# A change to a kernel

A Trainium2 kernel in Tile for eight cores. Each change is traced through the code before it is run; then its result is given, and at the end why.

## The inputs

From the reference program:

~~~python
D_MODEL = 2048
BATCH = 1
SEQ = 256
DEPTH = 1
GLA_HEADS = 4
GLA_DK = D_MODEL // 16
GLA_DV = D_MODEL // 8
GLA_GATE_RANK = 16
GLA_GATE_TAU = 16.0
GLA_CHUNK = 64
CONV_WIDTH = 4
NSA_HEADS = 8
NSA_KV_HEADS = 2
NSA_GROUP = NSA_HEADS // NSA_KV_HEADS
NSA_HEAD_DIM = 128
CMP_BLOCK = 32
CMP_STRIDE = 16
CMP_HIDDEN = 128
SEL_BLOCK = 64
SEL_TOPK = 16
WINDOW = 512
Q_BLOCK = 128
D_FF = -(-8 * D_MODEL // (3 * 256)) * 256
EPS = 1e-6
NEG = -1e30
GLA_QK = GLA_HEADS * GLA_DK
GLA_VW = GLA_HEADS * GLA_DV
GLA_QKV = 2 * GLA_QK + GLA_VW
NSA_QW = NSA_HEADS * NSA_HEAD_DIM
NSA_KVW = NSA_KV_HEADS * NSA_HEAD_DIM
MIX_WIDTH = GLA_VW + NSA_QW
PROJ_SIZES = (GLA_QKV, GLA_GATE_RANK, GLA_VW, NSA_QW, NSA_KVW, NSA_KVW, NSA_KVW, NSA_KVW, NSA_KVW, NSA_KVW, 3 * NSA_HEADS)
PROJ_WIDTH = sum(PROJ_SIZES)
kernel_name = 'hybrid_gla_nsa_block'
_drawn_inputs = setup_float32
def setup_float32(seed: int = 0) -> dict:
    key = jax.random.key(0)
    ks = jax.random.split(key, 22)
    def dense(k, shape, fan_in):
        return jax.random.normal(k, shape, jnp.float32) * fan_in ** -0.5
    def gain(k, d):
        return 1.0 + 0.02 * jax.random.normal(k, (DEPTH, d), jnp.float32)
    dh = NSA_HEAD_DIM
    return {
        'x': jax.random.normal(ks[0], (BATCH, SEQ, D_MODEL), jnp.float32),
        'attn_norm_g': gain(ks[1], D_MODEL),
        'w_in': dense(ks[2], (DEPTH, D_MODEL, PROJ_WIDTH), D_MODEL),
        'gla_conv_w': dense(ks[3], (DEPTH, CONV_WIDTH, GLA_QKV), CONV_WIDTH),
        'gla_gate_w2': dense(ks[4], (DEPTH, GLA_GATE_RANK, GLA_QK), GLA_GATE_RANK),
        'gla_gate_b': 0.02 * jax.random.normal(ks[5], (DEPTH, GLA_QK), jnp.float32),
        'gla_norm_g': gain(ks[6], GLA_DV),
        'nsa_q_norm_g': gain(ks[7], dh),
        'nsa_kc_norm_g': gain(ks[8], dh),
        'nsa_ks_norm_g': gain(ks[9], dh),
        'nsa_kw_norm_g': gain(ks[10], dh),
        'cmp_k_pos': 0.1 * jax.random.normal(ks[11], (DEPTH, CMP_BLOCK, dh), jnp.float32),
        'cmp_k_w1': dense(ks[12], (DEPTH, CMP_BLOCK * dh, CMP_HIDDEN), CMP_BLOCK * dh),
        'cmp_k_w2': dense(ks[13], (DEPTH, CMP_HIDDEN, dh), CMP_HIDDEN),
        'cmp_v_pos': 0.1 * jax.random.normal(ks[14], (DEPTH, CMP_BLOCK, dh), jnp.float32),
        'cmp_v_w1': dense(ks[15], (DEPTH, CMP_BLOCK * dh, CMP_HIDDEN), CMP_BLOCK * dh),
        'cmp_v_w2': dense(ks[16], (DEPTH, CMP_HIDDEN, dh), CMP_HIDDEN),
        'w_out': dense(ks[17], (DEPTH, MIX_WIDTH, D_MODEL), MIX_WIDTH),
        'ffn_norm_g': gain(ks[18], D_MODEL),
        'w_gate': dense(ks[19], (DEPTH, D_MODEL, D_FF), D_MODEL),
        'w_up': dense(ks[20], (DEPTH, D_MODEL, D_FF), D_MODEL),
        'w_down': dense(ks[21], (DEPTH, D_FF, D_MODEL), D_FF),
    }
def setup_float32(seed=0):
    import zlib
    import numpy as np
    out = dict(_drawn_inputs(seed))
    spreads = {}
    factors = {'attn_norm_g': 4.508,
     'gla_gate_w2': 4.034,
     'gla_gate_b': 187.674,
     'gla_norm_g': 6.426,
     'nsa_q_norm_g': 8.0,
     'nsa_kc_norm_g': 200.0,
     'nsa_ks_norm_g': 8.0,
     'nsa_kw_norm_g': 8.0,
     'cmp_k_pos': 8.0,
     'ffn_norm_g': 13.061,
     'cmp_v_pos': 8.0}
    for name, (base, spread) in spreads.items():
        noise = np.random.default_rng([zlib.crc32(name.encode()), seed]).standard_normal(out[name].shape)
        drawn = base * np.exp(spread * noise) if base else spread * noise
        out[name] = __import__('jax').numpy.asarray(drawn.astype(out[name].dtype))
    for name, factor in factors.items():
        out[name] = (out[name] * factor).astype(out[name].dtype)
    return out
def setup_inputs():
    return {k: jnp.asarray(v).astype(jnp.bfloat16) for k, v in setup_float32(0).items()}
~~~

## The kernel

This version passes the check below. Parts that the changes do not touch are left out, as marked.

~~~python
from contextlib import ExitStack
import concourse.bass as bass
from concourse import mybir
from concourse.masks import make_identity
F32 = mybir.dt.float32
F16 = mybir.dt.float16
BF = mybir.dt.bfloat16
A = mybir.ActivationFunctionType
OP = mybir.AluOpType
AX = mybir.AxisListType
ALL8 = ("core_a", "core_b", "hbm")
GROUPS = [list(range(8))]
EPS = 1e-6
NEG = -1e30
FF = 704
CHUNKS = ((0, 384), (384, 320))
def input_shard_spec():
    return {
        "w_out": (None, None, ALL8),
        "w_gate": (None, None, ALL8),
        "w_up": (None, None, ALL8),
# ... lines 22 to 24 left out
def kernel(tc, ins, outs):
    nc = tc.nc
    out = outs[0]
    x = ins["x"][0]
    w_in = ins["w_in"][0]
    pid = nc.partition_id()
    with (
        tc.tile_pool(name="sb", bufs=1) as sb,
        ExitStack() as early,
        tc.manual_schedule(engines={mybir.EngineType.SP, mybir.EngineType.PE}),
        tc.tile_pool(name="ps", bufs=8, space=bass.MemoryType.PSUM) as pp,
    ):
        def bank(shape, dtype=F32, name="bk"):
# ... lines 38 to 45 stand in the diff
        recv_m = [sb.tile([128, 8, 256], BF, name=f"recv_m{i}") for i in range(2)]
        send_g = [sb.tile([128, 129], F32, name=f"send_g{i}") for i in range(2)]
        recv_g = [sb.tile([128, 8, 129], F32, name=f"recv_g{i}") for i in range(2)]
        recvs = [recv_kv, recv_h, *recv_d, *recv_m, *recv_g]
        h32 = [sb.tile([128, 256], F32, name=f"h32{i}") for i in range(2)]
        rf = [sb.tile([128, 1], F32, name=f"rf{i}") for i in range(2)]
        rowT = sb.tile([128, 18], F32, name="rowT")
        wo = sb.tile([128, 16, 256], BF, name="wo")
        xm = sb.tile([128, 2, 256], BF, name="xm")
        wg = sb.tile([128, 16, FF], BF, name="wg")
        wu = sb.tile([128, 16, FF], BF, name="wu")
        id_bf = sb.tile([128, 128], BF, name="id_bf")
        id_f = sb.tile([128, 128], F32, name="id_f")
        ones_bf = sb.tile([128, 1], BF, name="ones_bf")
        hTs = [sb.tile([128, 2, 128], F32, name=f"hT{i}") for i in range(2)]
        sqhs = [sb.tile([128, 2, 128], BF, name=f"sqh{i}") for i in range(2)]
        mhalf = sb.tile([128, 4], F32, name="mhalf")
        ea = early.enter_context(tc.tile_pool(name="ea", bufs=1))
        wk = early.enter_context(tc.tile_pool(name="wk", bufs=2))
        xt = ea.tile([128, 2, 2048], BF, name="xt")
        for i in range(2):
            nc.sync.dma_start(out=xt[:, i, :], in_=x[i * 128:(i + 1) * 128, :])
        rows = ea.tile([18, 128], BF, name="rows")
        nc.scalar.dma_start(out=rows[0:16, :], in_=ins["attn_norm_g"][0].rearrange("(k p) -> k p", p=128))
        nc.scalar.dma_start(out=rows[16:18, :], in_=ins["ffn_norm_g"][0].rearrange("(k p) -> k p", p=128))
        make_identity(nc, id_bf[:])
        id_h = ea.tile([128, 128], F16, name="id_h")
# ... lines 73 to 91 stand in the diff
                in_=w_in[:, src0].rearrange("(k p) n -> p k n", p=128),
            )
        def rsqrt_mean(dst, src, n):
# ... lines 95 to 100 stand in the diff
        for i in range(2):
# ... lines 102 to 122 stand in the diff
                    )
                else:
                    for a in range(4):
                        k = 4 * kk + a
                        nc.scalar.activation(nT[:, k, i * 128:(i + 1) * 128], pb[:, a, :], A.Copy, scale=rowT[:, k:k + 1])
        def proj_T(dst, c0, m):
            for k in range(16):
                nc.tensor.matmul(dst, w[:, k, c0:c0 + m], nT[:, k, :], start=k == 0, stop=k == 15)
        def proj(dst, i, c0, n):
            for k in range(16):
                nc.tensor.matmul(dst, nT[:, k, i * 128:(i + 1) * 128], w[:, k, c0:c0 + n], start=k == 0, stop=k == 15)
        with tc.collective(replica_groups=GROUPS, shared_outs=[r[:] for r in recvs], sems=6) as cc:
            s_kv, s_h, s_m0, s_m1, s_g0, s_g1 = cc.sems
            s_m, s_g = (s_m0, s_m1), (s_g0, s_g1)
            def gather(s, dst, src):
                n = cc.remote_dma_broadcast_einops(dst[:], src[:], remote_sem=s, repeat="R p f -> S p R f")
                cc.wait_inc(s, n, acquire=[dst[:]])
            def scatter(s, dst, src):
                n = cc.remote_dma_broadcast_einops(dst[:], src[:], remote_sem=s, rearrange="R P S F -> S P R F")
                cc.wait_inc(s, n, acquire=[dst[:]])
            with tc.If(pid < 4) as arm:
                h = nc.s_assert_within(pid, 0, 3, skip_runtime_bounds_check_because="this arm runs on cores 0 to 3 only")
                gather(s_kv, recv_d[0], send_d)
                gather(s_h, recv_d[1], send_d)
                load_cols(0, 256, bass.ds(h * 256 + 2064, 256))
                load_cols(256, 16, slice(2048, 2064))
                load_cols(272, 128, bass.ds(h * 128 + 512, 128))
                gw2 = ea.tile([16, 128], BF, name="gw2")
                nc.sync.dma_start(out=gw2[:], in_=ins["gla_gate_w2"][0][:, bass.ds(h * 128, 128)])
                rows2 = ea.tile([17, 128], BF, name="rows2")
                cw = ins["gla_conv_w"][0]
                for c, c0 in enumerate((h * 128, h * 128 + 512, h * 256 + 1024, h * 256 + 1152)):
                    nc.sync.dma_start(out=rows2[4 * c:4 * c + 4, :], in_=cw[:, bass.ds(c0, 128)])
                nc.sync.dma_start(out=rows2[16:17, :], in_=ins["gla_gate_b"][0:1, bass.ds(h * 128, 128)])
                load_cols(400, 128, bass.ds(h * 128, 128))
# ... lines 158 to 163 stand in the diff
                    out=tri[:], in_=tri[:], pattern=[[1, 128]], compare_op=OP.is_ge, fill=0.0, base=0, channel_multiplier=-1
                )
                st = ea.tile([128, 384], BF, name="st")
                nc.gpsimd.memset(st[:], 0.0)
                ke = ea.tile([128, 8, 256], BF, name="ke")
                nc.gpsimd.memset(ke[:], 0.0)
                kx = ea.tile([128, 8, 256], BF, name="kx")
                row2T = ea.tile([128, 17], F32, name="row2T")
                lrT = ea.tile([16, 256], F16, name="lrT")
                lr = ea.tile([128, 2, 16], F16, name="lr")
                uq = [ea.tile([128, 256], F16, name=f"uq{c}") for c in range(4)]
                diag = ea.tile([128, 16, 128], F16, name="diag")
# ... lines 176 to 179 left out
                pog = [bank([128, 272]) for _ in range(2)]
# ... lines 181 to 183 left out
                p2 = bank([128, 17], BF)
                nc.tensor.transpose(p2[:], rows2[:], id_bf[0:17, 0:17])
                nc.vector.tensor_copy(row2T[:], p2[:])
                def project(c, c0):
                    pq = bank([128, 256])
                    proj_T(pq[:], c0, 128)
                    nc.vector.tensor_copy(uq[c][:], pq[:])
                def conv_silu(c):
                    for t in range(4):
                        jj = 4 * c + t
                        nc.gpsimd.tensor_scalar(diag[:, jj, :], id_h[:], row2T[:, jj:jj + 1], None, OP.mult)
                    pv = bank([128, 256])
# ... lines 196 to 198 left out
                    th = wk.tile([128, 256], F32, name="th")
                    nc.scalar.activation(th[:], pv[:], A.Tanh, scale=0.5)
                    nc.vector.scalar_tensor_tensor(qk[:, c, :], th[:], 1.0, pv[:], OP.add, OP.mult)
                plr = bank([16, 256], F16)
                for i in range(2):
                    nc.tensor.transpose(plr[:, i * 128:(i + 1) * 128], lr[:, i, :], id_h[:])
                nc.vector.tensor_copy(lrT[:], plr[:])
                project(1, 272)
                pz = bank([128, 256])
                nc.tensor.matmul(pz[:], gw2[:], lrT[:], start=True, stop=True)
                za = wk.tile([128, 256], F32, name="za")
                zm = wk.tile([128, 256], F32, name="zm")
                nc.scalar.activation(za[:], pz[:], A.Abs, bias=row2T[:, 16:17])
                nc.vector.tensor_scalar(zm[:], pz[:], row2T[:, 16:17], 0.0, OP.add, OP.min)
                nc.scalar.activation(za[:], za[:], A.Exp, scale=-1.0)
                nc.scalar.activation(za[:], za[:], A.Ln, bias=1.0)
                nc.vector.tensor_tensor_scan(Bc[:], zm[:], za[:], 0.0, OP.add, OP.subtract)
                refs = wk.tile([128, 8], F32, name="refs")
                nc.vector.tensor_scalar(refs[:], Bc[:, 15::32], 1.0 / 16, None, OP.mult)
                qx = wk.tile([128, 256], F32, name="qx")
                bq = wk.tile([128, 256], F32, name="bq")
# ... lines 220 to 225 left out
                for r in range(8):
                    n = 32 * (r + 1)
                    nc.scalar.activation(kx[:, r, 0:n], Bc[:, 0:n], A.Exp, scale=-1.0 / 16, bias=refs[:, r:r + 1])
                nc.scalar.activation(qx[:], bq[:], A.Exp, scale=1.0 / 16)
                nc.vector.tensor_scalar(qx[:], qx[:], 1e30, 128 ** -0.5 / 8, OP.min, OP.mult)
                project(0, 400)
                conv_silu(1)
                for r in range(8):
                    n = 32 * (r + 1)
                    nc.vector.scalar_tensor_tensor(
                        ke[:, r, 0:n], kx[:, r, 0:n], 1e30, qk[:, 1, 0:n], OP.min, OP.mult
# ... lines 237 to 239 left out
                nc.vector.tensor_tensor(qt[:], qx[:], qk[:, 0, :], OP.mult)
                project(3, 656)
                conv_silu(2)
                pst = bank([128, 384])
# ... lines 244 to 250 left out
                nc.scalar.copy(st[:, 128:256], pst[:, 128:256])
                nc.vector.copy_predicated(st[:, 256:384], tri[:].bitcast(mybir.dt.uint32), pst[:, 256:384])
                sgs = []
                for i in range(2):
                    sg = wk.tile([128, 256], F32, name="sg")
                    nc.scalar.activation(sg[:], pog[i][:, 0:256], A.Tanh, scale=0.5)
                    nc.vector.scalar_tensor_tensor(sg[:], sg[:], 1.0, pog[i][:, 0:256], OP.add, OP.mult)
                    nc.vector.scalar_tensor_tensor(sg[:], sg[:], 0.5, gnb[:], OP.mult, OP.mult)
                    sgs.append(sg)
                conv_silu(3)
                pvs = [bank([128, 256], BF) for _ in range(2)]
                for c in range(2):
                    for i in range(2):
                        nc.tensor.transpose(pvs[i][:, c * 128:(c + 1) * 128], qk[:, 2 + c, i * 128:(i + 1) * 128], id_bf[:])
# ... lines 265 to 267 left out
                for i in range(2):
                    po = bank([128, 256])
# ... lines 270 to 274 left out
                    jk = wk.tile([128, 256], F32, name="jk")
                    rs = wk.tile([128, 1], F32, name="rs")
                    nc.scalar.activation(jk[:], po[:], A.Square, scale=1.0 / 16, accum_out=rs[:])
                    rsqrt_mean(rs[:], rs[:], 1)
                    mx = wk.tile([128, 256], BF, name="mx")
                    nc.vector.scalar_tensor_tensor(mx[:], po[:], rs[:], sgs[i][:], OP.mult, OP.mult)
                    mxs.append(mx)
                for i in range(2):
                    pm = bank([128, 256], BF)
                    for c in range(2):
                        nc.tensor.transpose(pm[:, c * 128:(c + 1) * 128], mxs[i][:, c * 128:(c + 1) * 128], id_bf[:])
                    nc.scalar.copy(send_m[i][:], pm[:])
                    gather(s_m[i], recv_m[i], send_m[i])
# ... lines 288 to 320 stand in the diff
                    out=mcaus[:], in_=mcaus[:], pattern=[[-1, 128]], compare_op=OP.is_ge, fill=NEG, base=0, channel_multiplier=1
                )
                mcmp = ea.tile([128, 2, 2, 15], BF, name="mcmp")
                nc.gpsimd.memset(mcmp[:], 0.0)
                nc.gpsimd.affine_select(
                    out=mcmp[:], in_=mcmp[:], pattern=[[128, 2], [0, 2], [-16, 15]], compare_op=OP.is_ge, fill=NEG, base=-31,
                    channel_multiplier=1,
                )
                valid = ea.tile([128, 2], F32, name="valid")
                nc.gpsimd.memset(valid[:], 1.0)
# ... lines 331 to 414 stand in the diff
                    S = 128 * (i + 1)
                    ps_ = bank([128, 2, S])
                    for a in range(2):
                        nc.tensor.matmul(ps_[:, a, :], qT[:, i, hh, :], kT[:, a, 0:S], start=True, stop=False)
# ... lines 419 to 453 stand in the diff
                    ppt = bank([128, 2, S], BF)
                    for a in range(2):
                        for s in range(i + 1):
                            nc.tensor.transpose(
                                ppt[:, a, s * 128:(s + 1) * 128], prs[i, hh][:, a, s * 128:(s + 1) * 128], id_bf[:]
                            )
                    prT = ea.tile([128, 2, S], BF, name=f"prT{i}{hh}")
                    if n % 2:
                        nc.scalar.copy(prT[:], ppt[:])
# ... lines 463 to 473 stand in the diff
                sc = wk.tile([128, 2, 2, 15], F32, name="sc")
                mx4 = wk.tile([128, 4], F32, name="mx4")
# ... lines 476 to 482 stand in the diff
                nc.vector.tensor_reduce(sm4[:], sc4, AX.X, OP.add)
                nc.vector.reciprocal(sm4[:], sm4[:])
                nc.vector.tensor_tensor(
                    sm4[:].rearrange("p (i h) -> p i h", h=2), sm4[:].rearrange("p (i h) -> p i h", h=2), gate3[:, :, 0::3], OP.mult
                )
                nc.vector.tensor_tensor(pcb[:], sc4, sm4[:].unsqueeze(2).to_broadcast([128, 4, 15]), OP.mult)
                poms = {}
                for i, hh in units:
                    po = poms[i, hh] = bank([128, 128])
                    for a in range(2):
                        for s in range(i + 1):
                            nc.tensor.matmul(
                                po[:], kvs[:, 2 * a + 1, s, :], prTs[i, hh][:, a, s * 128:(s + 1) * 128],
                                start=a == 0 and s == 0, stop=False,
                            )
                for i in range(2):
                    ppc = bank([15, 2, 128], BF)
                    for hh in range(2):
                        nc.tensor.transpose(ppc[:, hh, :], pcb[:, 2 * i + hh, :], id_bf[:])
                    pcT = wk.tile([15, 2, 128], BF, name="pcT")
                    nc.vector.tensor_copy(pcT[:], ppc[:])
                    for hh in range(2):
                        nc.tensor.matmul(poms[i, hh][:], vc[:], pcT[:, hh, :], start=False, stop=True)
# ... lines 506 to 542 stand in the diff
            send_o = [la.tile([128, 256], BF, name=f"send_o{i}") for i in range(2)]
            recv_o = [la.tile([128, 8, 256], BF, name=f"recv_o{i}") for i in range(2)]
            for i in range(2):
                nc.vector.memset(send_f[i][1][64:128, 256:384], 0.0)
            wd = la.tile([128, 8, 6, 256], BF, name="wd")
            wdn = ins["w_down"][0].rearrange("(r f) n -> f r n", r=8)
            for m in range(5):
                track(nc.sync.dma_start(out=wd[:, :, m, :], in_=wdn[m * 128:m * 128 + 128]))
            track(nc.sync.dma_start(out=wd[0:64, :, 5, :], in_=wdn[640:704]))
            recvs = [*recv_f[0], *recv_f[1], *recv_o]
            with tc.collective(replica_groups=GROUPS, shared_outs=[r[:] for r in recvs], sems=len(recvs)) as cc:
                sems = list(cc.sems)
                def exchange(dst, src):
                    s = sems.pop(0)
                    n = cc.remote_dma_broadcast_einops(dst[:], src[:], remote_sem=s, repeat="R p f -> S p R f")
                    cc.wait_inc(s, n, acquire=[dst[:]])
                for i in range(2):
                    nc.vector.tensor_reduce(
                        rf[i][:], recv_g[i][:, :, 128:129].rearrange("p r o -> p o r"), AX.X, OP.add
                    )
                    rsqrt_mean(rf[i][:], rf[i][:], 1)
                def finish(i, c, hd):
                    n = CHUNKS[c][1]
                    phd = bank([128, 3, 128], BF)
                    for m in range(3):
                        mw = min(128, n - 128 * m)
                        nc.tensor.transpose(phd[0:mw, m, :], hd[:, m * 128:m * 128 + mw], id_bf[:])
# ... lines 570 to 575 left out
                    exchange(recv_f[i][c], send_f[i][c])
                def h_rows(i):
                    pht = bank([128, 256])
                    for c in range(2):
                        nc.tensor.transpose(pht[:, c * 128:(c + 1) * 128], hTs[i][:, c, :], id_f[:])
                    nc.scalar.copy(h32[i][:], pht[:])
                pds = [None, None]
                def down(i, ks):
                    if pds[i] is None:
                        pds[i] = bank([128, 256], name=f"pd{i}")
                    for n in ks:
                        c, r, m = n // 24, n // 3 % 8, n % 3
                        mm = 3 * c + m
                        kw = 64 if mm == 5 else 128
                        nc.tensor.matmul(
                            pds[i][:], recv_f[i][c][0:kw, r, m * 128:m * 128 + 128], wd[0:kw, r, mm, :],
# ... lines 592 to 594 left out
                for i in range(2):
                    for c, (c0, n) in enumerate(CHUNKS):
                        pg = bank([128, n])
                        pu = bank([128, n])
# ... lines 599 to 623 left out
~~~

## The check

Each version is built for the chip and then run in the instruction-level simulator with its race detector on. The run must end, and the outputs must be finite and agree with the reference within bounds. A version can fail by a data race, a semaphore race, a deadlock, NaN or inf, wrong values, a read of memory that it has not written, or a refusal by the build. The simulator fills memory that was never written with NaN and refuses most reads of bytes that still belong to an earlier tile. Tile gives a tile its slot at its first write; tiles of one tag take their slots in the order in which the code first writes them, while other ready work may be reordered; a deadlock over slots is found when the kernel is built.

## Change 1, to the kernel above

~~~diff
--- before.py
+++ after.py
@@ -38,8 +38,8 @@
             return pp.tile(shape, dtype, name=name, tag="bk")
         send_kv = sb.tile([128, 8, 256], F16, name="send_kv")
         recv_kv = sb.tile([128, 8, 256], F16, name="recv_kv")
-        send_h = sb.tile([128, 8, 15], F32, name="send_h")
-        recv_h = sb.tile([128, 8, 15], F32, name="recv_h")
+        send_h = sb.tile([128, 30], F16, name="send_h")
+        recv_h = sb.tile([128, 8, 30], F16, name="recv_h")
         send_d = sb.tile([128, 4], F32, name="send_d")
         recv_d = [sb.tile([128, 8, 4], F32, name=f"recv_d{i}") for i in range(2)]
         send_m = [sb.tile([128, 256], BF, name=f"send_m{i}") for i in range(2)]
@@ -73,19 +73,33 @@
         nc.vector.memset(mhalf[:], -0.5)
         warm = ea.tile([128, 4], F32, name="warm")
         nc.scalar.activation(warm[:], mhalf[:], A.Exp)
-        nc.vector.tensor_copy(id_h[:], id_bf[:])
+        nc.gpsimd.tensor_copy(id_h[:], id_bf[:])
         nc.vector.tensor_copy(id_f[:], id_bf[:])
         nc.vector.memset(ones_bf[:], 1.0)
         nc.vector.memset(send_d[:], 0.0)
         w = ea.tile([128, 16, 792], BF, name="w")
+        SYNC = mybir.DependencyInfo(mybir.DependencyClass.Sync, mybir.DependencyReason.DATA)
         chain = []
-        def track(d):
+        def track(d, *after):
+            if len(chain) > 2:
+                tc.add_manual_dep(d.ins, chain[-3].ins.name, SYNC, reason="bounded prefetch depth")
+            for one in after:
+                tc.add_manual_dep(d.ins, one.ins.name, SYNC, reason="the exchange goes first")
             chain.append(d)
-            if len(chain) > 3:
-                tc.add_manual_dep(
-                    d.ins, chain[-4].ins.name, mybir.DependencyInfo(mybir.DependencyClass.Sync, mybir.DependencyReason.DATA),
-                    reason="bounded prefetch depth",
-                )
+        def load_ffn(c, qr, *after):
+            c0, n = CHUNKS[c]
+            for dst, nm in ((wg, "w_gate"), (wu, "w_up")):
+                track(nc.sync.dma_start(
+                    out=dst[:, qr * 4:qr * 4 + 4, c0:c0 + n],
+                    in_=ins[nm][0][qr * 512:qr * 512 + 512, c0:c0 + n].rearrange("(k p) n -> p k n", p=128),
+                ), *after)
+        def load_out():
+            track(nc.sync.dma_start(out=wo[:], in_=ins["w_out"][0].rearrange("(k p) n -> p k n", p=128)))
+            track(nc.sync.dma_start(out=xm[:], in_=x[:, bass.ds(pid * 256, 256)].rearrange("(i p) n -> p i n", p=128)))
+        def keep_warm(n):
+            pw = bank([128, 128])
+            for _ in range(n):
+                nc.tensor.matmul(pw[:], id_bf[:], id_bf[:], start=True, stop=True)
         def load_cols(dst0, n, src0):
             nc.sync.dma_start(
                 out=w[:, :, dst0:dst0 + n],
@@ -95,6 +109,7 @@
             nc.vector.tensor_scalar(dst, src, 1.0 / n, EPS, OP.mult, OP.add)
             nc.gpsimd.tensor_tensor(dst, dst, mhalf[0:dst.shape[0], 0:dst.shape[1]], OP.pow)
         nT = ea.tile([128, 16, 256], F16, name="nT")
+        keep_warm(24)
         pt = bank([128, 18], BF)
         nc.tensor.transpose(pt[:], rows[:], id_bf[0:18, 0:18])
         nc.vector.tensor_copy(rowT[:], pt[:])
@@ -102,21 +117,27 @@
             ssq = ea.tile([128, 2], F32, name=f"ssq{i}")
             jka = ea.tile([128, 1024], BF, name=f"jka{i}")
             jkb = ea.tile([128, 1024], BF, name=f"jkb{i}")
-            nc.scalar.activation(jka[:], xt[:, i, 0:1024], A.Square, scale=2048 ** -0.5, accum_out=ssq[:, 0:1])
-            nc.vector.scalar_tensor_tensor(
-                jkb[:], xt[:, i, 1024:2048], 1.0 / 2048, xt[:, i, 1024:2048], OP.mult, OP.mult, accum_out=ssq[:, 1:2]
-            )
+            if i == 0:
+                nc.scalar.activation(jka[:], xt[:, i, 0:1024], A.Square, scale=2048 ** -0.5, accum_out=ssq[:, 0:1])
+                nc.vector.scalar_tensor_tensor(
+                    jkb[:], xt[:, i, 1024:2048], 1.0 / 2048, xt[:, i, 1024:2048], OP.mult, OP.mult, accum_out=ssq[:, 1:2]
+                )
+            else:
+                nc.vector.scalar_tensor_tensor(
+                    jkb[:], xt[:, i, 1024:2048], 1.0 / 2048, xt[:, i, 1024:2048], OP.mult, OP.mult, accum_out=ssq[:, 1:2]
+                )
+                nc.scalar.activation(jka[:], xt[:, i, 0:1024], A.Square, scale=2048 ** -0.5, accum_out=ssq[:, 0:1])
             rstd = ea.tile([128, 1], F32, name=f"rstd{i}")
             nc.vector.scalar_tensor_tensor(rstd[:], ssq[:, 0:1], EPS, ssq[:, 1:2], OP.add, OP.add)
             nc.gpsimd.tensor_tensor(rstd[:], rstd[:], mhalf[:, 0:1], OP.pow)
             dg = ea.tile([128, 128], F16, name=f"dg{i}")
-            nc.vector.tensor_scalar(dg[:], id_h[:], rstd[:], None, OP.mult)
+            nc.gpsimd.tensor_scalar(dg[:], id_h[:], rstd[:], None, OP.mult)
             for kk in range(4):
                 pb = bank([128, 4, 128])
                 for a in range(4):
                     k = 4 * kk + a
                     nc.tensor.matmul(pb[:, a, :], xt[:, i, k * 128:(k + 1) * 128], dg[:], start=True, stop=True)
-                if kk % 2 == 0:
+                if kk % 2 == 0 or (i == 1 and kk == 3):
                     nc.vector.tensor_tensor(
                         nT[:, 4 * kk:4 * kk + 4, i * 128:(i + 1) * 128], pb[:],
                         rowT[:, 4 * kk:4 * kk + 4].unsqueeze(2).to_broadcast([128, 4, 128]), OP.mult,
@@ -158,6 +179,9 @@
                 load_cols(528, 256, bass.ds(h * 256 + 1024, 256))
                 gnb = ea.tile([128, 256], BF, name="gnb")
                 nc.sync.dma_start(out=gnb[:], in_=ins["gla_norm_g"][0:1, :].to_broadcast([128, 256]))
+                load_out()
+                for qr in range(4):
+                    load_ffn(0, qr)
                 tri = ea.tile([128, 128], F32, name="tri")
                 nc.gpsimd.memset(tri[:], 1.0)
                 nc.gpsimd.affine_select(
@@ -288,33 +312,41 @@
             with arm.Else():
                 j = nc.s_assert_within(pid, 4, 7, skip_runtime_bounds_check_because="this arm runs on cores 4 to 7 only") - 4
                 kv = j // 2
-                par = j % 2
-                w1 = ea.tile([128, 16, 128], BF, name="w1")
-                w2 = ea.tile([128, 2, 128], BF, name="w2")
-                rows3 = ea.tile([20, 128], BF, name="rows3")
-                row3T = ea.tile([128, 20], F32, name="row3T")
+                w1 = ea.tile([128, 16, 256], BF, name="w1")
+                w2 = ea.tile([128, 128], BF, name="w2")
+                rows3 = ea.tile([4, 128], BF, name="rows3")
+                rowsp = ea.tile([16, 256], BF, name="rowsp")
+                row3T = ea.tile([128, 4], F32, name="row3T")
+                posT = ea.tile([128, 2, 16], F16, name="posT")
                 qa = ea.tile([128, 2, 262], F32, name="qa")
-                qa_n = ea.tile([128, 2, 2, 128], F16, name="qa_n")
+                qh = ea.tile([128, 2, 256], F16, name="qh")
                 gate3 = ea.tile([128, 2, 6], F32, name="gate3")
+                for n, nm in enumerate(("nsa_q_norm_g", "nsa_kc_norm_g", "nsa_ks_norm_g", "nsa_kw_norm_g")):
+                    nc.gpsimd.dma_start(out=rows3[n:n + 1, :], in_=ins[nm][0:1, :])
                 load_cols(0, 256, bass.ds(j * 256 + 4624, 256))
                 load_cols(256, 256, bass.ds(j * 256 + 3088, 256))
                 load_cols(512, 6, bass.ds(j * 6 + 5648, 6))
-                load_cols(520, 256, bass.ds(kv * 256 + 4112, 256))
-                for n, (nm, isk) in enumerate((("k", pid < 6), ("v", pid >= 6))):
+                load_cols(520, 128, bass.ds(j * 128 + 4112, 128))
+                for nm, mine in (("k", pid < 6), ("v", pid >= 6)):
                     nc.sync.dma_start(
-                        out=w1[:],
-                        in_=ins[f"cmp_{nm}_w1"][0][bass.ds(par * 2048, 2048), :].rearrange("(p d) n -> d p n", d=128),
-                        cond=isk,
-                    )
+                        out=w1[:], in_=ins[f"cmp_{nm}_w1"][0].rearrange("(g p e) n -> p g (e n)", p=128, e=2), cond=mine
+                    )
+                for nm, mine in (("k", pid < 6), ("v", pid >= 6)):
                     nc.sync.dma_start(
-                        out=rows3[0:16, :], in_=ins[f"cmp_{nm}_pos"][0][bass.ds(par * 16, 16), :], cond=isk
-                    )
-                for n, nm in enumerate(("nsa_q_norm_g", "nsa_kc_norm_g", "nsa_ks_norm_g", "nsa_kw_norm_g")):
-                    nc.sync.dma_start(out=rows3[16 + n:17 + n, :], in_=ins[nm][0:1, :])
-                for n, nm in enumerate(("k", "v")):
-                    nc.sync.dma_start(out=w2[:, n, :], in_=ins[f"cmp_{nm}_w2"][0])
+                        out=rowsp[:], in_=ins[f"cmp_{nm}_pos"][0].rearrange("(g u) d -> g (u d)", u=2), cond=mine
+                    )
+                    nc.sync.dma_start(out=w2[:], in_=ins[f"cmp_{nm}_w2"][0], cond=mine)
+                load_out()
+                load_ffn(0, 0)
+                pw4 = ea.tile([128, 4, 4], F32, name="pw4")
+                nc.vector.memset(pw4[:], 0.0)
+                nc.vector.memset(pw4[:, 0::2, :], -0.5)
+                perm = ea.tile([128, 2, 2, 128], F16, name="perm")
+                nc.vector.memset(perm[:], 0.0)
+                for e in range(2):
+                    for u in range(2):
+                        nc.vector.tensor_copy(perm[:, e, u, u * 64:u * 64 + 64], id_h[:, e::2])
                 nc.gpsimd.memset(send_kv[:, 0:4, :], 0.0)
-                nc.gpsimd.memset(send_h[:, 0:4, :], 0.0)
                 mcaus = ea.tile([128, 128], BF, name="mcaus")
                 nc.gpsimd.memset(mcaus[:], 0.0)
                 nc.gpsimd.affine_select(
@@ -331,84 +363,114 @@
                 nc.gpsimd.affine_select(
                     out=valid[:], in_=valid[:], pattern=[[128, 2]], compare_op=OP.is_ge, fill=0.0, base=-31, channel_multiplier=1
                 )
+                rk = wk.tile([128, 2, 2], F32, name="rk")
+                pks = []
                 for i in range(2):
                     pk = bank([128, 256])
                     proj(pk[:], i, 0, 256)
+                    kj = wk.tile([128, 128], F32, name="kj")
                     for v in range(2):
-                        nc.vector.tensor_copy(
+                        nc.scalar.activation(
+                            kj[:], pk[:, v * 128:(v + 1) * 128], A.Square, scale=128 ** -0.5, accum_out=rk[:, i, v:v + 1]
+                        )
+                    pks.append(pk)
+                rk4 = rk[:].rearrange("p i v -> p (i v)")
+                nc.vector.tensor_scalar(rk4, rk4, EPS, None, OP.add)
+                nc.gpsimd.tensor_tensor(rk4, rk4, pw4[:, bass.ds(j, 1), :].rearrange("p a b -> p (a b)"), OP.pow)
+                for i in range(2):
+                    for v in range(2):
+                        nc.vector.tensor_scalar(
                             send_kv[:, 4 + 2 * v:6 + 2 * v, i * 128:(i + 1) * 128],
-                            pk[:, v * 128:(v + 1) * 128].unsqueeze(1).to_broadcast([128, 2, 128]),
+                            pks[i][:, v * 128:(v + 1) * 128].unsqueeze(1).to_broadcast([128, 2, 128]),
+                            rk[:, i, v:v + 1], None, OP.mult,
                         )
                 scatter(s_kv, recv_kv, send_kv)
                 for i in range(2):
                     pq = bank([128, 262])
                     proj(pq[:], i, 256, 262)
                     nc.scalar.copy(qa[:, i, :], pq[:])
+                    nc.vector.tensor_copy(qh[:, i, :], pq[:, 0:256])
                 sq = wk.tile([128, 2, 256], F32, name="sq")
                 nc.scalar.activation(sq[:], qa[:, :, 0:256], A.Square, scale=128 ** -0.5)
-                rq = wk.tile([128, 4], F32, name="rq")
+                rq = ea.tile([128, 4], F32, name="rq")
                 nc.vector.tensor_reduce(rq[:], sq[:].rearrange("p i (h d) -> p (i h) d", d=128), AX.X, OP.add)
                 rsqrt_mean(rq[:], rq[:], 1)
-                nc.vector.tensor_tensor(
-                    qa_n[:],
-                    qa[:, :, 0:256].rearrange("p i (h d) -> p i h d", d=128),
-                    rq[:].rearrange("p (i h) -> p i h", h=2).unsqueeze(3).to_broadcast([128, 2, 2, 128]),
-                    OP.mult,
-                )
-                p3 = bank([128, 20], BF)
-                nc.tensor.transpose(p3[:], rows3[:], id_bf[0:20, 0:20])
+                cT = ea.tile([128, 256], F16, name="cT")
+                pc = bank([128, 256])
+                proj_T(pc[:], 520, 128)
+                nc.scalar.copy(cT[:], pc[:])
+                p3 = bank([128, 4], BF)
+                nc.tensor.transpose(p3[:], rows3[:], id_bf[0:4, 0:4])
                 nc.vector.tensor_copy(row3T[:], p3[:])
                 gs = wk.tile([128, 3], F32, name="gs")
-                nc.vector.tensor_scalar(gs[:], row3T[:, 17:20], row3T[:, 16:17], 128 ** -0.5, OP.mult, OP.mult)
-                ca = ea.tile([128, 2, 15, 16], F16, name="ca")
-                cT = ea.tile([128, 2, 256], F32, name="cT")
-                for v in range(2):
-                    pc = bank([128, 256])
-                    proj_T(pc[:], 520 + 128 * v, 128)
-                    nc.scalar.copy(cT[:, v, :], pc[:])
-                    nc.vector.tensor_tensor(
-                        ca[:, v, :, :],
-                        cT[:, v, bass.ds(par * 16, 240)].rearrange("p (b o) -> p b o", o=16),
-                        row3T[:, 0:16].unsqueeze(1).to_broadcast([128, 15, 16]),
-                        OP.add,
-                    )
-                ph = bank([128, 2, 15])
-                for p in range(16):
-                    nc.tensor.matmul(ph[:], w1[:, p, :], ca[:, :, :, p], start=p == 0, stop=p == 15)
-                for v in range(2):
-                    nc.vector.tensor_copy(
-                        send_h[:, 4 + 2 * v:6 + 2 * v, :], ph[:, v, :].unsqueeze(1).to_broadcast([128, 2, 15])
-                    )
-                scatter(s_h, recv_h, send_h)
+                nc.vector.tensor_scalar(gs[:], row3T[:, 1:4], row3T[:, 0:1], 128 ** -0.5, OP.mult, OP.mult)
                 qT = ea.tile([128, 2, 2, 128], F16, name="qT")
                 pq = bank([128, 2, 2, 128], F16)
                 for i in range(2):
                     for hh in range(2):
-                        nc.tensor.transpose(pq[:, i, hh, :], qa_n[:, i, hh, :], id_h[:])
+                        nc.tensor.transpose(pq[:, i, hh, :], qh[:, i, hh * 128:(hh + 1) * 128], id_h[:])
                 nc.vector.tensor_copy(qT[:], pq[:])
+                ca = ea.tile([128, 2, 128], F16, name="ca")
+                pca = bank([128, 2, 256])
+                for e in range(2):
+                    for u in range(2):
+                        nc.tensor.matmul(pca[:, e, 0:255], perm[:, e, u, :], cT[:, u:u + 255], start=u == 0, stop=u == 1)
+                nc.vector.tensor_copy(ca[:], pca[:, :, 0::2])
+                ppos = bank([128, 2, 16], BF)
+                for e in range(2):
+                    nc.tensor.transpose(ppos[:, e, :], rowsp[:, e::2], id_bf[0:16, 0:16])
+                nc.vector.tensor_copy(posT[:], ppos[:])
+                ph = bank([128, 15])
+                pp_ = bank([128, 1])
+                for g in range(16):
+                    for e in range(2):
+                        nc.tensor.matmul(
+                            pp_[:], w1[:, g, e * 128:(e + 1) * 128], posT[:, e, g:g + 1],
+                            start=g == 0 and e == 0, stop=g == 15 and e == 1,
+                        )
+                for g in range(16):
+                    for e in range(2):
+                        nc.tensor.matmul(
+                            ph[:], w1[:, g, e * 128:(e + 1) * 128], ca[:, e, g:g + 113:8],
+                            start=g == 0 and e == 0, stop=g == 15 and e == 1,
+                        )
+                hk = wk.tile([128, 15], F32, name="hk")
+                ht = wk.tile([128, 15], F32, name="ht")
+                hb = wk.tile([128, 15], F16, name="hb")
+                posb = wk.tile([128, 1], F32, name="posb")
+                nc.vector.tensor_copy(posb[:], pp_[:])
+                nc.vector.tensor_scalar(hk[:], ph[:], posb[:], None, OP.add)
+                nc.scalar.activation(ht[:], hk[:], A.Tanh, scale=0.5)
+                nc.vector.scalar_tensor_tensor(hb[:], ht[:], 1.0, hk[:], OP.add, OP.mult)
+                pz = bank([15, 128])
+                nc.tensor.matmul(pz[:], hb[:], w2[:], start=True, stop=True)
+                zz = wk.tile([15, 2, 128], F16, name="zz")
+                zj = wk.tile([15, 128], F32, name="zj")
+                rc = wk.tile([15, 1], F32, name="rc")
+                nc.scalar.activation(zj[:], pz[:], A.Square, scale=0.5 * 128 ** -0.5, accum_out=rc[:])
+                rsqrt_mean(rc[:], rc[:], 1)
+                nc.vector.tensor_scalar(zz[:, 1, :], pz[:], 0.5, None, OP.mult)
+                nc.vector.tensor_scalar(zz[:, 0, :], pz[:], rc[:], 0.5, OP.mult, OP.mult)
                 gt = wk.tile([128, 2, 6], F32, name="gt")
                 nc.scalar.activation(gt[:], qa[:, :, 256:262], A.Tanh, scale=0.5)
                 nc.vector.tensor_scalar(gate3[:], gt[:], 0.5, 0.5, OP.mult, OP.add)
                 for hh in range(2):
                     nc.vector.tensor_tensor(gate3[:, :, 3 * hh], gate3[:, :, 3 * hh], valid[:], OP.mult)
                 kvs = recv_kv[:, 4:8, :].rearrange("p s (i d) -> p s i d", i=2)
-                kview = kvs.rearrange("p (a b) i d -> p a b i d", b=2)[:, :, 0]
-                kn = wk.tile([128, 2, 2, 128], F32, name="kn")
-                nc.scalar.activation(kn[:], kview, A.Square, scale=128 ** -0.5)
-                rk = wk.tile([128, 4], F32, name="rk")
-                nc.vector.tensor_reduce(rk[:], kn[:].rearrange("p a i d -> p (a i) d"), AX.X, OP.add)
-                rsqrt_mean(rk[:], rk[:], 1)
-                knh = wk.tile([128, 2, 2, 128], F16, name="knh")
-                nc.vector.tensor_tensor(
-                    knh[:], kview, rk[:].rearrange("p (a i) -> p a i", i=2).unsqueeze(3).to_broadcast([128, 2, 2, 128]), OP.mult
-                )
                 kT = ea.tile([128, 2, 256], F16, name="kT")
                 pk = bank([128, 2, 256], F16)
                 for a in range(2):
                     for i in range(2):
-                        nc.tensor.transpose(pk[:, a, i * 128:(i + 1) * 128], knh[:, a, i, :], id_h[:])
-                for a in range(2):
-                    nc.scalar.activation(kT[:, a, :], pk[:, a, :], A.Copy, scale=gs[:, 1 + a:2 + a])
+                        nc.tensor.transpose(pk[:, a, i * 128:(i + 1) * 128], kvs[:, 2 * a, i, :], id_h[:])
+                nc.scalar.activation(kT[:, 0, :], pk[:, 0, :], A.Copy, scale=gs[:, 1:2])
+                nc.vector.tensor_scalar(kT[:, 1, :], pk[:, 1, :], gs[:, 2:3], None, OP.mult)
+                pzt = bank([128, 2, 16], F16)
+                for n in range(2):
+                    nc.tensor.transpose(pzt[:, n, 0:15], zz[:, n, :], id_h[0:15, 0:15])
+                nc.vector.tensor_copy(send_h[:].rearrange("p (n b) -> p n b", n=2), pzt[:, :, 0:15])
+                gather(s_h, recv_h, send_h)
+                for qr in range(1, 4):
+                    load_ffn(0, qr, cc.last_trigger)
                 units = [(i, hh) for i in range(2) for hh in range(2)]
                 psc, nms, sms, prs = {}, {}, {}, {}
                 for i, hh in units:
@@ -419,35 +481,18 @@
                         nc.tensor.matmul(ps_[:, a, S - 128:S], id_bf[:], mcaus[:], start=False, stop=True)
                     nm = ea.tile([128, 2], F32, name=f"nm{i}{hh}")
                     nc.vector.tensor_reduce(nm[:], ps_[:], AX.X, OP.max, negate=True)
+                    rqu = rq[:, 2 * i + hh:2 * i + hh + 1]
+                    nc.vector.tensor_scalar(nm[:], nm[:], rqu, None, OP.mult)
                     pr = ea.tile([128, 2, S], BF, name=f"pr{i}{hh}")
                     sm = ea.tile([128, 2], F32, name=f"sm{i}{hh}")
                     for a in range(2):
-                        nc.scalar.activation(pr[:, a, :], ps_[:, a, :], A.Exp, bias=nm[:, a:a + 1], accum_out=sm[:, a:a + 1])
+                        nc.scalar.activation(pr[:, a, :], ps_[:, a, :], A.Exp, bias=nm[:, a:a + 1], scale=rqu, accum_out=sm[:, a:a + 1])
                     cf = ea.tile([128, 2], F32, name=f"cf{i}{hh}")
                     nc.vector.reciprocal(cf[:], sm[:])
                     nc.vector.tensor_tensor(cf[:], cf[:], gate3[:, i, 3 * hh + 1:3 * hh + 3], OP.mult)
                     for a in range(2):
                         nc.vector.tensor_scalar(pr[:, a, :], pr[:, a, :], cf[:, a:a + 1], None, OP.mult)
                     prs[i, hh] = pr
-                hk = wk.tile([128, 2, 15], F32, name="hk")
-                hv = recv_h[:, 4:8, :].rearrange("p (a b) n -> p a b n", b=2)
-                nc.vector.tensor_tensor(hk[:], hv[:, :, 0], hv[:, :, 1], OP.add)
-                ht = wk.tile([128, 2, 15], F32, name="ht")
-                nc.scalar.activation(ht[:], hk[:], A.Tanh, scale=0.5)
-                nc.vector.tensor_scalar(ht[:], ht[:], 0.5, 0.5, OP.mult, OP.add)
-                hb = wk.tile([128, 2, 15], F16, name="hb")
-                nc.vector.tensor_tensor(hb[:], ht[:], hk[:], OP.mult)
-                pzk = bank([15, 2, 128])
-                for a in range(2):
-                    nc.tensor.matmul(pzk[:, a, :], hb[:, a, :], w2[:, a, :], start=True, stop=True)
-                vc = ea.tile([15, 128], F16, name="vc")
-                zj = wk.tile([15, 128], F32, name="zj")
-                rc = wk.tile([15, 1], F32, name="rc")
-                nc.scalar.activation(zj[:], pzk[:, 0, :], A.Square, scale=128 ** -0.5, accum_out=rc[:])
-                rsqrt_mean(rc[:], rc[:], 1)
-                kcn = wk.tile([15, 128], F16, name="kcn")
-                nc.vector.tensor_scalar(kcn[:], pzk[:, 0, :], rc[:], None, OP.mult)
-                nc.vector.tensor_copy(vc[:], pzk[:, 1, :])
                 prTs = {}
                 for n, (i, hh) in enumerate(units):
                     S = 128 * (i + 1)
@@ -463,11 +508,16 @@
                     else:
                         nc.vector.tensor_copy(prT[:], ppt[:])
                     prTs[i, hh] = prT
-                    if n == 1:
-                        kcT = ea.tile([128, 15], F16, name="kcT")
-                        pkc = bank([128, 16], F16)
-                        nc.tensor.transpose(pkc[:, 0:15], kcn[:], id_h[0:15, 0:15])
-                        nc.vector.tensor_scalar(kcT[:], pkc[:, 0:15], gs[:, 0:1], None, OP.mult)
+                kcT = ea.tile([128, 15], F16, name="kcT")
+                vcT = ea.tile([128, 15], F16, name="vcT")
+                vc = ea.tile([15, 128], F16, name="vc")
+                nc.vector.tensor_scalar(
+                    kcT[:].unsqueeze(1), recv_h[:, bass.ds(kv + 4, 1), 0:15], gs[:, 0:1], None, OP.mult
+                )
+                nc.vector.tensor_copy(vcT[:].unsqueeze(1), recv_h[:, bass.ds(kv + 6, 1), 15:30])
+                pvc = bank([15, 128], F16)
+                nc.tensor.transpose(pvc[:], vcT[:], id_h[:])
+                nc.scalar.copy(vc[:], pvc[:])
                 pcc = bank([128, 2, 2, 15])
                 for i, hh in units:
                     nc.tensor.matmul(pcc[:, i, hh, :], qT[:, i, hh, :], kcT[:], start=True, stop=True)
@@ -476,7 +526,8 @@
                 sm4 = wk.tile([128, 4], F32, name="sm4")
                 pcb = wk.tile([128, 4, 15], BF, name="pcb")
                 sc4 = sc[:].rearrange("p i h n -> p (i h) n")
-                nc.vector.tensor_tensor(sc[:], pcc[:], mcmp[:], OP.add)
+                nc.vector.tensor_tensor(sc[:], pcc[:], rq[:].rearrange("p (i h) -> p i h", h=2).unsqueeze(3).to_broadcast([128, 2, 2, 15]), OP.mult)
+                nc.vector.tensor_tensor(sc[:], sc[:], mcmp[:], OP.add)
                 nc.vector.tensor_reduce(mx4[:], sc4, AX.X, OP.max)
                 nc.vector.tensor_tensor(sc4, sc4, mx4[:].unsqueeze(2).to_broadcast([128, 4, 15]), OP.subtract)
                 nc.scalar.activation(sc[:], sc[:], A.Exp)
@@ -506,37 +557,37 @@
                     nc.scalar.copy(send_m[i][:, 0:128], poms[i, 0][:])
                     nc.vector.tensor_copy(send_m[i][:, 128:256], poms[i, 1][:])
                     gather(s_m[i], recv_m[i], send_m[i])
-            track(nc.sync.dma_start(out=wo[:], in_=ins["w_out"][0].rearrange("(k p) n -> p k n", p=128)))
-            track(nc.sync.dma_start(out=xm[:], in_=x[:, bass.ds(pid * 256, 256)].rearrange("(i p) n -> p i n", p=128)))
-            for c0, n in CHUNKS:
-                for qr in range(4):
-                    for dst, nm in ((wg, "w_gate"), (wu, "w_up")):
-                        track(nc.sync.dma_start(
-                            out=dst[:, qr * 4:qr * 4 + 4, c0:c0 + n],
-                            in_=ins[nm][0][qr * 512:qr * 512 + 512, c0:c0 + n].rearrange("(k p) n -> p k n", p=128),
-                        ))
             early.close()
+            first = None
             for i in range(2):
-                phh = bank([128, 2, 128])
+                sqh = sqhs[i]
+                phs = []
                 for c in range(2):
-                    nc.tensor.matmul(phh[:, c, :], xm[:, i, c * 128:(c + 1) * 128], id_bf[:], start=True, stop=False)
+                    ph = bank([128, 128])
+                    phs.append(ph)
+                    nc.tensor.matmul(ph[:], xm[:, i, c * 128:(c + 1) * 128], id_bf[:], start=True, stop=False)
                     for k in range(16):
-                        nc.tensor.matmul(
-                            phh[:, c, :], wo[:, k, c * 128:(c + 1) * 128],
+                        mm = nc.tensor.matmul(
+                            ph[:], wo[:, k, c * 128:(c + 1) * 128],
                             recv_m[i][:, k // 2, (k % 2) * 128:(k % 2) * 128 + 128], start=False, stop=k == 15,
                         )
-                sqh = sqhs[i]
-                nc.scalar.activation(sqh[:], phh[:], A.Square, scale=2048 ** -0.5)
-                for c in range(2):
+                        first = first or mm
+                    nc.scalar.activation(sqh[:, c, :], ph[:], A.Square, scale=2048 ** -0.5)
                     nc.vector.tensor_scalar(
-                        send_g[i][:, c * 64:(c + 1) * 64].bitcast(BF), phh[:, c, :], rowT[:, 16 + c:17 + c], None, OP.mult
+                        send_g[i][:, c * 64:(c + 1) * 64].bitcast(BF), ph[:], rowT[:, 16 + c:17 + c], None, OP.mult
                     )
                 pss = bank([128, 1])
                 for c in range(2):
                     nc.tensor.matmul(pss[:], sqh[:, c, :], ones_bf[:], start=c == 0, stop=c == 1)
                 nc.vector.tensor_copy(send_g[i][:, 128:129], pss[:])
+                if i == 0:
+                    load_ffn(1, 0, first)
                 gather(s_g[i], recv_g[i], send_g[i])
-                nc.scalar.copy(hTs[i][:], phh[:])
+                for c in range(2):
+                    nc.scalar.copy(hTs[i][:, c, :], phs[c][:])
+            for qr in range(1, 4):
+                load_ffn(1, qr, cc.last_trigger)
+            keep_warm(24)
         with tc.tile_pool(name="la", bufs=1, reuse_waits="tile") as la, tc.tile_pool(name="lw", bufs=2, reuse_waits="tile") as lw:
             send_f = [[la.tile([128, 384], BF, name=f"send_f{i}{c}") for c in range(2)] for i in range(2)]
             recv_f = [[la.tile([128, 8, 384], BF, name=f"recv_f{i}{c}") for c in range(2)] for i in range(2)]
~~~

### Trace

1. The hunks in order.
- `send_h`/`recv_h` become F16 `[128,30]` and `[128,8,30]`.
- `id_h` and `dg` move to gpsimd. `track` is rewritten; `load_ffn`, `load_out` and `keep_warm` are new (tag `bk`).
- One `keep_warm(24)` precedes `pt`. The i=1 statistics are reordered, and kk=3 of i=1 goes to the vector path.
- GLA arm: `load_out` and four `load_ffn(0, qr)`.
- NSA arm: `w1`, `w2`, `rows3`, `rowsp`, `posT`, `qh`, `pw4` and `perm` are new or resized. k is normalised before the `s_kv` scatter, compression is one head and kind per core, and `s_h` becomes a gather.
- Scores: q stays raw and `rq` is applied later. `kcT` and `vcT` come from `recv_h` at dynamic slots.
- After the arms: one bank per c, `load_ffn(1, ...)`, and a final `keep_warm(24)`.

2. `keep_warm`: does a bank that is written and never read harm anything? All 24 matmuls have `start=True` and write `[128,128]` F32 (512 B) into their own tile. PE writes complete in program order. `id_bf` is made before the first call and lives in `sb`. No reader sees the result; closed.

3. Early statistics. `dg` on gpsimd reads SBUF only (`id_h`, `rstd`), which is legal. The vector form for i=1, kk=3 writes `nT[:, 12:16, 128:256]`, the same elements that four activations wrote. Closed.

4. Columns and slots. The projection offsets are kc 4112, vc 4368, ks 4624, vs 4880, kw 5136, vw 5392. `j * 128 + 4112` gives kc0, kc1, vc0, vc1 for j=0..3. `pid < 6` selects k weights for j=0,1 and v weights for j=2,3, which matches. `bass.ds(kv + 4, 1)` therefore reads kc of head kv, and `kv + 6` reads vc of head kv, with slots at most 7.

5. `s_h`: can slots 0..3 be read unwritten, or the count be short? Cores 0–3 run `gather(s_h, recv_d[1], send_d)`; cores 4–7 run `gather(s_h, recv_h, send_h)`. Each core hears eight senders on `s_h`, once each. In `recv_h` only slots 4–7 are filled, and the reads touch only 4–7. `send_h[:].rearrange(...)` covers all 30 columns before the gather. The old scatter also reached all eight cores. Closed.

6. Early k normalisation. `rk[:, i, v:v+1]` takes the mean square. `pw4[:, 0::2, :]` is -0.5 for j=0,2 (ks, kw) and 0 for j=1,3 (vs, vw), so v is multiplied by a positive number to the power 0, that is 1. The dynamic slice is `[128,1,4]`, merged to `[128,4]`, the shape of `rk4`. gpsimd touches only SBUF. `send_kv` slots 4–7 are filled by v=0,1 and slots 0–3 by memset. Closed.

7. Compression indexing. `w1[p, g, e*128+n]` is weight row 256g+2p+e. `rowsp[g, 2q+e]` transposes to `posT[q, e, g]`, the same flat index. `perm` sends d=2m+e to output u*64+m; the two matmuls read `cT[:, 0:255]` and `cT[:, 1:256]`. At even x=2t, row q<64 holds position 2t and q≥64 holds 2t+1. `pca[:, :, 0::2]` ends at x=254, which is written; column 255 is not read.
For block b, pair g: `g:g+113:8` gives t=g+8b, b=0..14. First trip g=0: 0..112. Middle trip g=7: 7..119. Last trip g=15: 15..127, within 128. This equals positions 16b+2g+u. Closed.

8. Accumulation flags: `pca` holds two groups in one 2 KiB bank. The Trainium skill's PSUM page says a `first_mm` clears the bits of the whole bank but not its data. e=0 finishes (u=0, u=1) before e=1 starts, so its sums stay. `pp_` and `ph` are separate banks, each with 32 matmuls, start at (0,0) and stop at (15,1). Closed.

9. Activation scale. `hb` is (tanh+1)·hk, twice SiLU. `rc` uses `0.5 * 128 ** -0.5` and both `zz` rows use 0.5, so the factor is undone, and EPS is added to the true mean. Closed.

10. Narrow transposes. The PSUM page warns that an odd count of 2-byte outputs zeroes the following half-word. In `pzt` `[128,2,16]` each 15-long run starts at an even slot and the spill lands on unused column 15. `p3` is 4 wide, `ppos` 16, `pvc` 128. Closed.

11. Deferred `rq`. It is positive and per row, so the max commutes: `nm = -max*rqu` with `scale=rqu` gives the same exponent. `mcmp` is added after the `rq` product; fully masked rows give exp(0) and `valid` zeroes the gate. `gs` now takes row 0 as q and 1:4 as kc, ks, kw, matching the load order. `kcT` at a gain near 200 is of order 10², within F16. Closed.

12. Bank slots in the NSA arm. The first eight are pk0, pk1, pq0, pq1, pc, p3, pq, pca; `ppos` needs one of them back, such as pk0. pk0's readers need only ACT, DVE and gpsimd work and its own matmuls and pk1's. No later PE instruction feeds them. After the arms: two ph plus pss twice, plus pw, is seven. No slot cycle. ACT and DVE sharing pk or ph in one bank are serialised by Tile.

13. Space. `w1` grows 4096 B, `perm` 1024 B, `rowsp` 512 B. `cT` drops 1536 B, `ca` 448 B, and with two buffers `kn` and `knh` drop 6144 B while `kj` and `zz` add 2048 B. The net is a decrease.

14. `track`. `chain[-3]` before the append is the same distance as the old `chain[-4]` after it. But `chain` now runs through both arms: GLA appends 2+8, so the first Else `wo` DMA names a GLA-arm DMA. Would cores 4–7 wait for an instruction they never run? Both arms already write `w` and share `bk` slots, so perhaps edges between sibling arms arise in any case. How a manual edge between arms is lowered is not shown; the printed lines show no wait left unsatisfied, but this stays the largest doubt.

15. `cc.last_trigger` and `first`. Quarters 1–3 wait for the `s_h` trigger, which needs `pzt` and nothing later on SP. `load_ffn(1, 0, first)` waits for the first `wo` matmul, whose `wo` load is already queued. Chunk 0 has quarters 0–3 in each arm and chunk 1 quarters 0–3 after; nothing is missing.

16. Weighing. No certain fault is found. The riskiest new access is the dynamic `recv_h` read, closed by the `j * 128 + 4112` ordering and the `s_h` wait. The residual risk is a hang from the cross-arm edge. The forecast is a pass.

Verdict before the run: it passes the check (chance of passing: 77 in 100).

### Result

The version deadlocked.

~~~text
concourse.bass_interp.DeadlockException: Deadlock detected!
Core 0, ins I-275, BassTileConditionalBlock from kernel.py::164 deadlocked waiting for instruction I-303, InstDMACopy from kernel.py::92 to complete in instruction I-275
Core 0, ins I-275, BassTileConditionalBlock from kernel.py::164 deadlocked waiting for instruction I-304, InstDMACopy from kernel.py::92 to complete in instruction I-275
Core 0, ins I-1034, BassTilePoolBoundary (release boundary of pool wk) from kernel.py::560 deadlocked waiting for instruction I-532, InstTensorScalarPtr from kernel.py::282 to complete in instruction I-1034
Core 0, ins I-1034, BassTilePoolBoundary (release boundary of pool wk) from kernel.py::560 deadlocked waiting for instruction I-400, InstActivation from kernel.py::252 to complete in instruction I-1034
Core 0, ins I-1034, BassTilePoolBoundary (release boundary of pool wk) from kernel.py::560 deadlocked waiting for instruction I-507, InstActivation from kernel.py::224 to complete in instruction I-1034
Core 0, ins I-1034, BassTilePoolBoundary (release boundary of pool wk) from kernel.py::560 deadlocked waiting for instruction I-526, InstActivation from kernel.py::280 to complete in instruction I-1034
Core 0, ins I-1034, BassTilePoolBoundary (release boundary of pool wk) from kernel.py::560 deadlocked waiting for instruction I-677, InstTensorScalarPtr from kernel.py::382 to complete in instruction I-1034
Core 0, ins I-1034, BassTilePoolBoundary (release boundary of pool wk) from kernel.py::560 deadlocked waiting for instru
~~~

## Trying a fix

Step 14 raised this edge and left it open. The block I-275, the `tc.If` at line 164, waits for I-303 and I-304, `load_ffn` DMAs (line 92) likely in its own first arm: `chain[-3]` in `arm.Else()` names that arm. `wk`'s I-1034 only follows. The chain must restart per arm and at the join.

~~~diff
--- before.py
+++ after.py
@@ -311,4 +311,5 @@
                     gather(s_m[i], recv_m[i], send_m[i])
             with arm.Else():
+                chain.clear()
                 j = nc.s_assert_within(pid, 4, 7, skip_runtime_bounds_check_because="this arm runs on cores 4 to 7 only") - 4
                 kv = j // 2
@@ -559,4 +560,5 @@
                     gather(s_m[i], recv_m[i], send_m[i])
             early.close()
+            chain.clear()
             first = None
             for i in range(2):
~~~

With `chain` empty at each boundary, every depth edge stays inside one arm or after the join, so the block no longer waits on its own DMA. Data order does not rest on the dropped edges, and no memory is added. The message names two DMAs where three edges crossed, and it is cut. A fault behind the deadlock, such as an edge on `cc.last_trigger` or wrong values, remains possible. Chance of passing: 77 in 100.

The patched version passed the check.

The run confirms that emptying `chain` at both places cures the fault for the check; the patched version was not run on a chip. "The chain must restart per arm and at the join" is proven only for the pair, since no run tested either line alone. The forecast's "three edges crossed" counts the edges between the arms; three more crossed the join. Given up is the depth bound across the join, where `first` and `cc.last_trigger` still hold the chunk 1 loads.

## Why change 1 failed

An `If` is scheduled as one discrete unit, so a manual Sync edge from a DMA of one arm to a DMA of the other makes the block depend on its own contents. The edge comes from `add_manual_dep` in `track`, not from the data. The message does not name the dependent DMA, but of the manual edges printed, those of the Else arm's first three tracked DMAs are the ones that reach the first arm's copies from outside it. The kernel before the change was protected because it called `track` only after both arms had been written.

On a chip. The build stops while the instructions are being ordered, so no program exists and nothing reaches a chip.

The trace in hindsight. Step 14 found the place and let it go. Its question was whether cores 4–7 would wait at run time for an instruction they never run, whereas the message reports a block on core 0 that waits for its own contents. It reasoned that "edges between sibling arms arise in any case" from `w` and `bk`, which does not clear an edge forced by `add_manual_dep`. The printed `mybir.DependencyClass.Sync` edge, together with the rule that an `If` is a discrete unit, was enough to forecast a failure.

Step 14 also stopped at one edge, where three Else DMAs and three DMAs after the join take edges that cross. Step 15 looked at `load_ffn(1, 0, first)` for its `first` edge alone, and not at `chain[-3]`, which then named an Else-arm DMA. The runs do not show whether those edges after the join were a fault; the patched version removes them too.

No second fault showed in the check: the patched version passed.

To carry over. When a change moves calls to a helper that keeps a Python list of earlier instructions into `If`/`Else` arms, list what the list holds at each arm's start and after the join, and check that no manual dependency reaches from one arm into another. Look at edges that cross the join as well, although no run here tested them alone.
